# A change to a kernel

A Trainium2 kernel in raw Bass. Each change is traced through the code before it is run; then its result is given, and at the end why.

## The inputs

From the reference program:

~~~python
D_MODEL = 1024
BATCH = 1
SEQ = 2048
DEPTH = 1
CTX_LEN = 256
GRID_W = 64
EXPAND = 2
MIX_WIDTH = EXPAND * D_MODEL
HGRN_WIDTH = MIX_WIDTH // 2
FOURIER_WIDTH = MIX_WIDTH - HGRN_WIDTH
HGRN_HEAD_DIM = 128
HGRN_HEADS = HGRN_WIDTH // HGRN_HEAD_DIM
FOURIER_GROUPS = 4
FOURIER_GROUP_DIM = FOURIER_WIDTH // FOURIER_GROUPS
IN_WIDTH = 5 * HGRN_WIDTH + 2 * FOURIER_WIDTH
CHUNK = 32
POS_BASE = 10000.0
EPS = 1e-6
F_MIN = 1e-6
kernel_name = "hybrid_hgrn2_fnet_prefix"
F32 = jnp.float32
_drawn_inputs = setup_inputs
def setup_inputs(seed: int = 0) -> dict:
    key = jax.random.key(seed)
    ks = jax.random.split(key, 14)
    d = D_MODEL
    nrm = lambda k, s: jax.random.normal(k, s, dtype=F32)
    return {
        "x": nrm(ks[0], (BATCH, SEQ, d)),
        "c": nrm(ks[1], (BATCH, d)),
        "ctx": nrm(ks[2], (BATCH, CTX_LEN, d)),
        "c_ctx": nrm(ks[3], (d,)),
        "norm_w": 1.0 + 0.02 * nrm(ks[4], (DEPTH, d)),
        "w_ada": 0.5 * d ** -0.5 * nrm(ks[5], (DEPTH, d, 3 * d)),
        "b_ada": 0.01 * nrm(ks[6], (DEPTH, 3 * d)),
        "w_in": d ** -0.5 * nrm(ks[7], (DEPTH, d, IN_WIDTH)),
        "lower_bounds": 1.0 + 0.1 * nrm(ks[8], (2, DEPTH, HGRN_WIDTH)),
        "hgrn_norm_w": 1.0 + 0.02 * nrm(ks[9], (DEPTH, HGRN_WIDTH)),
        "w_fourier": FOURIER_GROUP_DIM ** -0.5 * nrm(ks[10], (DEPTH, FOURIER_GROUPS, FOURIER_GROUP_DIM, FOURIER_GROUP_DIM)),
        "b_fourier": 0.01 * nrm(ks[11], (DEPTH, FOURIER_WIDTH)),
        "w_out": MIX_WIDTH ** -0.5 * nrm(ks[12], (DEPTH, MIX_WIDTH, d)),
        "final_norm_w": 1.0 + 0.02 * nrm(ks[13], (d,)),
    }
def setup_inputs(seed=0):
    import zlib
    import numpy as np
    out = dict(_drawn_inputs(seed))
    spreads = {}
    factors = {'ctx': 51.148,
     'c_ctx': 64.0,
     'norm_w': 8.0,
     'b_ada': 8.0,
     'hgrn_norm_w': 27.864,
     'b_fourier': 51.017,
     'final_norm_w': 7.815}
    for name, (base, spread) in spreads.items():
        noise = np.random.default_rng([zlib.crc32(name.encode()), seed]).standard_normal(out[name].shape)
        drawn = base * np.exp(spread * noise) if base else spread * noise
        out[name] = __import__('jax').numpy.asarray(drawn.astype(out[name].dtype))
    for name, factor in factors.items():
        out[name] = (out[name] * factor).astype(out[name].dtype)
    return out
~~~

## The kernel

This version passes the check below. Parts that the changes do not touch are left out, as marked.

~~~python
from contextlib import ExitStack
from dataclasses import dataclass
import concourse.bass as bass
import numpy as np
from concourse import mybir
from concourse.alu_op_type import AluOpType as ALU
F32 = mybir.dt.float32
F32R = mybir.dt.float32r
U8 = mybir.dt.uint8
ACT = mybir.ActivationFunctionType
AX = mybir.AxisListType
P = 128
D = 1024
SEQ = 2048
CTX = 256
GRID_W = 64
KT = D // P
HEADS = 8
HG = HEADS * P
FG = 4
FC = 256
FW = FG * FC
MIX = HG + FW
NT = SEQ // P
GRP = 512
# ... lines 26 to 30 left out
DMA = 16
def mm3(nc, out, st_hi, st_lo, mv_hi, mv_lo, start, stop):
    nc.tensor.matmul(out, st_hi, mv_hi, start=start, stop=False)
    nc.tensor.matmul(out, st_hi, mv_lo, start=False, stop=False)
    return nc.tensor.matmul(out, st_lo, mv_hi, start=False, stop=stop)
# ... lines 36 to 41 left out
def wait_count(engine, sem, n):
    if n > 0:
        engine.wait_ge(sem, n)
# ... lines 45 to 48 left out
        self.nc, self.stage, self.stack, self.sems = nc, stage, ExitStack(), []
# ... lines 50 to 53 left out
    def clear(self, pool, but=()):
# ... lines 55 to 60 left out
    def at(self, name, shape, offset, dt=F32):
        return self.nc.alloc_sbuf_tensor_at(f"{self.stage}_{name}", shape, dt, offset=offset)
# ... lines 63 to 67 left out
    def sem(self, name):
        s = self.stack.enter_context(self.nc.semaphore(f"{self.stage}_{name}"))
        self.sems.append(s)
        return s
# ... lines 72 to 83 left out
KB = 1024
WORK = 78 * KB
HALF_LINE = 64
# ... lines 87 to 106 left out
def front(nc, block, r, work, spare, bank, x_rows, ctx_rows, w_ada, w_in, conds, b_ada, b_ada_cols, norm_w_cols, bounds_cols, row_codes, col_code, masks_in,
# ... lines 108 to 117 left out
    EVENS, ODDS = 3, 2
    EVEN_N, ODD_N = (HALF + 2) // EVENS, HALF // ODDS
    E_STEPS, STEPS = EVENS * KT, (EVENS + ODDS) * KT
    FILLS = [*((0, f) for f in range(KT + 1)), (1, KT), *((1, f) for f in range(KT)), (2, KT), (2, 0), (3, KT), *((2, f) for f in range(1, KT))]
    WAVE_FILL = len(FILLS)
    FIRST_FILL = WAVE_FILL + (EVENS + ODDS) * FG
    UNITS = 3 * NG
    LAST_FILL = FIRST_FILL + UNITS
# ... lines 126 to 169 left out
    mid_rows = r.at("mid_rows", [FG, HALF + 2], spare)
    mid_low_rows = r.at("mid_low_rows", [FG, HALF + 2], spare + 4160)
    mid_half = r.at("mid_half", [FG, QUART + 1], spare + 8320)
    mid_st = r.at("mid_st", [MID_K, HALF], spare + 4160, F32R)
# ... lines 174 to 186 left out
    bias, nw = r.at("bias", [P, 2 * KT], little + 128), r.at("nw", [P, KT], little + 192)
# ... lines 188 to 203 left out
    w_here, gate_bias_in, gate_out = (r.sem(n) for n in ("w_here", "gate_bias_in", "gate_out"))
    w_gate_in = [r.sem(f"w_gate_in{k}") for k in range(KT)]
    stored = [r.sem(f"stored{i}") for i in range(2)]
# ... lines 207 to 216 left out
    (row_set, mid_folded, mid_cleared, mid_high_done, mid_ready, summed, paired, w_folded, w_high_done, w_low_done, token_high_done, token_low_done, step_done,
     mid_copied, mid_stored) = (r.sem(n) for n in (
         "row_set", "mid_folded", "mid_cleared", "mid_high_done", "mid_ready", "summed", "paired", "w_folded", "w_high_done", "w_low_done", "token_high_done",
         "token_low_done", "step_done", "mid_copied", "mid_stored"))
    w_raw_here = [r.sem(f"w_raw_here{i}") for i in range(4)]
    token_here = [r.sem(f"token_here{i}") for i in range(4)]
# ... lines 223 to 228 stand in the diff
        return odd, j, k
    def wait_step(engine, s):
        odd, j, k = step_of(s)
        if odd and k == KT - 1:
# ... lines 233 to 235 left out
    def slot(s):
        odd = s >= E_STEPS
        return token_hi[odd][s % 4], token_raw[odd][s % 4], token_lo[odd][s % 4]
    def loaded_columns(s):
        odd, j, k = step_of(s)
        return ODD_N if odd else min(EVEN_N, HALF - j * EVEN_N)
    @block.gpsimd
    def _(pool):
# ... lines 244 to 262 left out
        pool.tensor_copy(mid_half[:, GRP:GRP + 1], mid_rows[:, GRP:GRP + 1]).then_inc(mid_folded, 1)
        pool.wait_ge(mid_folded, 2)
        pool.tensor_tensor(mid_rows[:, 0:GRP], mid_rows[:, 0:GRP], mid_rows[:, HALF:GRP:-1], ALU.subtract).then_inc(mid_folded, 1)
        pool.wait_ge(mid_folded, 3)
# ... lines 267 to 273 stand in the diff
    @block.sync
    def _(sp):
# ... lines 276 to 296 left out
        def load_tokens(s):
            odd, j, k = step_of(s)
# ... lines 299 to 362 left out
    def _(v):
# ... lines 364 to 428 left out
        def fold_wave_weights(k):
# ... lines 430 to 435 left out
            left, right = w_raw[k % 4][:, :, 1:P], w_raw[k % 4][:, :, 2 * P - 1:P:-1]
# ... lines 437 to 439 left out
            nc.vector.tensor_tensor(w_fold[k][:, :, 1:P], left, right, ALU.add).then_inc(w_folded, 1)
        def wave_weights_low(k):
            v.wait_ge(w_high_done, k + 1)
            nc.vector.tensor_tensor(w_mid[:, k, FG:2 * FG], w_raw[k % 4][:, :, P], w_mid[:, k, 0:FG].bitcast(F32), ALU.subtract)
            nc.vector.tensor_tensor(w_low[k][:], w_fold[k][:], w_high[k][:].bitcast(F32), ALU.subtract).then_inc(w_low_done, 1)
        def odd_weights_low(k):
# ... lines 446 to 454 stand in the diff
            n = loaded_columns(s)
            v.wait_ge(token_high_done, s + 1)
            if not odd and n < EVEN_N:
                nc.vector.tensor_copy(high[:, n:EVEN_N], h_hi[2][:, k, 0:EVEN_N - n])
                nc.vector.tensor_copy(low[:, n:EVEN_N], h_lo[2][:, k, 0:EVEN_N - n])
            nc.vector.tensor_tensor(low[:, 0:n], whole[:, 0:n], high[:, 0:n].bitcast(F32), ALU.subtract).then_inc(token_low_done, 1)
# ... lines 461 to 569 left out
    def _(act):
# ... lines 571 to 585 left out
        def modulate_rows(g):
            for k in range(KT):
# ... lines 588 to 590 left out
                nc.scalar.activation(tmp[e % TMP][:], bank[4 + e % 4][:], ACT.Identity, scale=mod_mul[:, k, 0:1],
                                     bias=mod_add[:, k, 0:1]).then_inc(modulated, 1)
# ... lines 593 to 621 left out
        def odd_weights_high(k):
            wait_step(act, E_STEPS - KT + k)
            nc.scalar.activation(w_high[k][:], w_odd[k][:], ACT.Copy).then_inc(w_high_done, 1)
        def tokens_high(s):
            n = loaded_columns(s)
            act.wait_ge(token_here[s % 4], (s // 4 + 1) * DMA)
            nc.scalar.activation(slot(s)[0][:, 0:n], slot(s)[1][:, 0:n], ACT.Copy).then_inc(token_high_done, 1)
# ... lines 629 to 635 stand in the diff
            nc.scalar.activation(mid_out[:], ps_mid, ACT.Copy).then_inc(mid_copied, 1)
            act.wait_ge(mid_copied, j + 1)
            act.dma_start(waves_mid[:, j * EVEN_N:(j + 1) * EVEN_N], mid_out[:]).then_inc(mid_stored, DMA)
        def evacuate_wave(turn, group):
            odd = turn >= EVENS
# ... lines 641 to 776 left out
        def turn_rows(g, first=0, end=KT):
# ... lines 778 to 985 left out
BASE = 8
MID = BASE // 2
LEVELS = (BASE, 16, 32, 64)
# ... lines 989 to 1015 left out
def heads(nc, block, r, front_room, work, spare, bank, handed, w_in, one_minus_lb, ident, masks, h_hi, h_lo, states, value_rows, scratch, o_rows):
    PROD, OPS, GATED, CHAIN, TOT = 8, 6, 7, 5, 5
    KEYS_T, INC, OUT = 6, 7, 8
    BANK_OF = (1, 2, 2, 2)
    PARTS = [slice(at, at + 32) for at in range(0, P, 32)]
# ... lines 1021 to 1029 left out
    FIRST_UNIT = [NG * n for n in FIRST_PIECE]
    RAW = work
    HC, VALUES, QUERY_W, GATE_W, OUT_ROWS, LITTLE = (work + HALF_LINE + i * KB for i in (60, 44, 28, 8, 24, 76))
# ... lines 1033 to 1064 left out
    w_here = r.sem("w_here")
    hi_done, lo_done = r.sem("hi_done"), r.sem("lo_done")
    proj_done, proj_copied = r.sem("proj_done"), r.sem("proj_copied")
    proj_stored = [r.sem(f"proj_stored{b}") for b in range(2)]
# ... lines 1069 to 1115 left out
        at = 2 * GRP // BASE - 2 * GRP // b
# ... lines 1117 to 1161 left out
        def turn(h, first=0):
            for j, (name, head) in list(enumerate(PIECES_OF[h]))[first:]:
                wait_count(pool, lo_done, FIRST_PIECE[h] + j)
                pool.dma_start(raw[:], w_view[:, :, bass.ds(PIECES[name][0] + head * P, P)]).then_inc(w_here, DMA)
# ... lines 1166 to 1173 left out
        for sem in handed.stored:
# ... lines 1175 to 1177 left out
        turn(0, first=1)
# ... lines 1179 to 1224 left out
        def turn(h, last):
            if h:
                start_state(h)
            for g in range(NG):
                if g == NG - 1 and last:
                    break
                if g < NG - 1:
                    load(h, g + 1, after=NG * h + g)
                else:
                    for b in range(2):
                        wait_count(sp, proj_stored[b], (FIRST_UNIT[h] // 2 + 6) * DMA)
                    load(h + 1, 0, after=NG * h + g)
# ... lines 1237 to 1400 left out
        def turn(h, last):
            for g in range(NG):
                step(h, g, last)
# ... lines 1404 to 1407 left out
    def _(v):
# ... lines 1409 to 1575 left out
        def turn(h, last):
            for g in range(NG):
                step(h, g, last)
# ... lines 1579 to 1590 left out
    return Leaving(product=product, proj_done=proj_done, proj_copied=proj_copied, proj_stored=proj_stored, key_t_copied=key_t_copied,
                   o_copied=o_copied, o_stored=o_stored, w_here=w_here, all_products=PROD * NG * HEADS,
                   all_units=FIRST_UNIT[HEADS], units_of_head=FIRST_UNIT[1], steps=NG * HEADS,
                   outputs=outputs, rows_out=rows_out, chain=chain)
HALF, QUART = SEQ // 2, SEQ // 4
TAIL_ROOM = 207 * KB + 256
SPARE = 12 * KB
MID_AT = 32
MID_K = 2 * MID_AT + FG
QT = QUART // P
def wave_tables():
    t, m = np.arange(QUART, dtype=np.int64)[:, None], np.arange(QUART, dtype=np.int64)[None, :]
# ... lines 1603 to 1611 stand in the diff
    chan = np.stack([np.cos(ang), np.sin(ang)]) / np.sqrt(SEQ * FC)
    last = np.zeros((FG, FC, FG))
    last[np.arange(FG), :, np.arange(FG)] = (-1.0) ** c / np.sqrt(SEQ * FC)
    by_row = lambda m: m.reshape(len(m), FC // P, P, -1).transpose(2, 0, 1, 3).reshape(P, -1)
    sign = (-1.0) ** np.arange(QUART)
    return (tab.reshape(-1, P, QUART).transpose(1, 0, 2).astype(np.float32),
# ... lines 1618 to 1624 stand in the diff
    F_FIRST = 6
    FOLD, SMALL_W, TAB = 0, 64 * KB + HALF_LINE, 80 * KB + 2 * HALF_LINE
    PARTS, ROWS, LITTLE = 144 * KB + 2 * HALF_LINE, 176 * KB + 3 * HALF_LINE, 204 * KB + 3 * HALF_LINE
# ... lines 1628 to 1636 stand in the diff
    halves = [at(f"halves{i}", [P, QUART + 1], FOLD + 4 * u_slot + 2112 * i) for i in range(2)]
    fold_hi, fold_lo = (at(n, [P, SEQ], FOLD + HALF_LINE + 33280 + 8 * KB * i, F32R) for i, n in enumerate(("fold_hi", "fold_lo")))
    fold = at("fold", [P, SEQ], FOLD + HALF_LINE + 33280 + 16 * KB)
    mid_st = at("mid_st", [MID_K, HALF], FOLD + HALF_LINE + 33280 + 24 * KB, F32R)
# ... lines 1641 to 1645 left out
    w = at("w", [P, CC, FC], SMALL_W + 4 * KB)
    cw = at("cw", [P, FC], SMALL_W + 6 * KB)
    cw_hi, cw_lo = (at(n, [P, 2, FC], SMALL_W + HALF_LINE + (8 + 4 * i) * KB, F32R) for i, n in enumerate(("cw_hi", "cw_lo")))
# ... lines 1649 to 1656 stand in the diff
    raw_sign = at("raw_sign", [P, QT, 2], LITTLE + 2 * KB + 32)
    mid_in = at("mid_in", [P, 1], LITTLE + 2 * KB + 352)
    mid_col = at("mid_col", [FG, 1], LITTLE + 2 * KB + 384)
    b_cols = at("b_cols", [P, FW // P], LITTLE + 2 * KB + 64)
    def w_slot(k):
        return FOLD + HALF_LINE + (k - KT) * 8 * KB if k >= KT else TAB + (2 * TAB_PLACE[k // 2] + k % 2) * 8 * KB
    w_hi = [at(f"w_hi{k}", [P, D], w_slot(k), F32R) for k in range(2 * KT)]
    w_raw, w_lo = ([at(f"{n}{k}", [P, D], w_slot(k) + 4 * KB, dt) for k in range(2 * KT)] for n, dt in (("w_raw", F32), ("w_lo", F32R)))
# ... lines 1665 to 1670 stand in the diff
    a_hi = [at(f"a_hi{i}", [P, KT, P], A_PLACE[i], F32R) for i in range(2)]
    a_raw, a_lo = ([at(f"{n}{i}", [P, KT, P], A_PLACE[i] + 4 * KB, dt) for i in range(2)] for n, dt in (("a_raw", F32), ("a_lo", F32R)))
    x = [at(f"x{b}", [P, D], ROWS + 4 * KB * b) for b in range(2)]
# ... lines 1674 to 1680 left out
    ps_y = bank[0:4]
    ps_p, ps_w = ([bank[i][:].rearrange("p (t n) -> p t n", t=2) for i in banks] for banks in ((4, 5, 7, 6), (6, 7)))
    ps_mid_w = ps_w[1][0:FG, 1, :]
    ps_top = bank[4]
    ps_o = [bank[6:8], bank[4:6], bank[0:2]]
    ps_t = [bank[2 + i][:].rearrange("p (k n) -> p k n", n=P) for i in range(2)]
    def sems(*names):
        return (r.sem(n) for n in names)
    chan_here, small_here = sems("chan_here", "small_here")
    u_here = [r.sem(f"u_here{b}") for b in range(2)]
# ... lines 1691 to 1708 stand in the diff
        "summed", "squared", "reduced", "rooted", "inverted", "scaled", "gated", "turned", "a_hi_done", "a_lo_done", "a_used")
# ... lines 1710 to 1728 stand in the diff
        return 4 * m + A_ORDER.index(a) + 1
    F_SPLITS = [*((t, 0, F_FIRST) for t in range(3)), *((t, F_FIRST, KT) for t in range(3)), *((t, 0, KT) for t in range(3, NT))]
    def f_set(t):
        return t if t < 3 else (t - 3) % 2
    def f_split(t, first_k):
# ... lines 1734 to 1740 stand in the diff
            pool.wait_ge(left.product[d], left.all_products)
        pool.memset(eps[:], EPS).then_inc(eps_set, 1)
        def load_w(k):
            pool.dma_start(w_raw[k][:], w_view[k]).then_inc(w_here[k], DMA)
        pool.wait_ge(fold_lo_done, 4 * FG)
# ... lines 1746 to 1753 left out
        for a in A_ORDER:
            pool.wait_ge(y_done, y_turn(M_LAST, a))
            load_w(2 * a)
            load_w(2 * a + 1)
        pool.wait_ge(out_stored[1], 2 * DMA)
        r.clear(pool, but=LATE)
# ... lines 1760 to 1789 stand in the diff
                sp.dma_start(o[d][b][:], o_rows[d][tok, :]).then_inc(o_here[b], DMA)
            sp.dma_start(ga[b][:], gate_a[:, tok].rearrange("(h p) t -> p h t", p=P)).then_inc(o_here[b], DMA)
        def load_x(t):
            tok, b = slice(t * P, (t + 1) * P), t % 2
            sp.dma_start(x[b][:], x_rows[tok, :]).then_inc(x_here[b], DMA)
# ... lines 1795 to 1804 left out
        sp.dma_start(mid_col[:], middle_col).then_inc(mid_here, DMA)
# ... lines 1806 to 1808 left out
        for d in range(2):
            sp.wait_ge(left.product[d], left.all_products)
# ... lines 1811 to 1819 stand in the diff
                if n + 2 < FG:
                    sp.wait_ge(fold_lo_done, 4 * (n + 1))
                    load_u(n + 2)
                sp.wait_ge(cw_done, 2 * n + 2)
# ... lines 1824 to 1842 stand in the diff
            sp.wait_ge(stored[c], FG * DMA)
        for n in range(3, 6):
            sp.wait_ge(f_hi_done, n - 2)
# ... lines 1846 to 1868 left out
    def _(v):
        def fold_again(n, a):
            src, op = u[a // 2][n % 2], (ALU.add, ALU.subtract, ALU.subtract, ALU.add)[a]
# ... lines 1872 to 1883 left out
            if a == 2:
# ... lines 1885 to 1889 left out
                nc.vector.tensor_tensor(out[:, EIGHTH + 1:QUART], half[:, 1:EIGHTH], half[:, QUART - 1:EIGHTH:-1],
                                        ALU.add).then_inc(fold_done, 1)
                return
            nc.vector.tensor_tensor(out, src[:, 0:QUART], src[:, HALF:QUART:-1], op).then_inc(fold_done, 1)
            if a == 3:
                v.wait_ge(fold_done, 5 * n + 4)
# ... lines 1896 to 1902 stand in the diff
            nc.vector.tensor_tensor(tab_lo[a][:], tab_raw[a][:], tab_hi[a][:].bitcast(F32), ALU.subtract).then_inc(table_lo_done, 1)
        def split_cw_low(n, i):
# ... lines 1905 to 1907 left out
            nc.vector.tensor_tensor(cw_lo[:, i], ps_w[i][:, 0, :], cw_hi[:, i].bitcast(F32), ALU.subtract).then_inc(cw_lo_done, 1)
        def split_middle_low(n):
            v.wait_ge(mid_hi_done, n + 1)
            wait_count(v, top_done, 2 * n)
            nc.vector.tensor_tensor(mid_lo[0:1, :], ps_w[0][0:1, 0, :], mid_hi[0:1, :].bitcast(F32), ALU.subtract).then_inc(mid_lo_done, 1)
        def split_p_low(n, f):
            a, t = f // 2, f % 2 * 2
            v.wait_ge(p_hi_done, 8 * n + f + 1)
            nc.vector.tensor_tensor(p_lo[a][:, t:t + 2, :], ps_p[f % 4], p_hi[a][:, t:t + 2, :].bitcast(F32),
# ... lines 1917 to 1941 stand in the diff
            if k >= KT:
                nc.vector.tensor_tensor(w_lo[k][:], w_raw[k][:], w_hi[k][:].bitcast(F32), ALU.subtract).then_inc(w_lo_done, 1)
# ... lines 1944 to 1949 stand in the diff
            v.wait_ge(f_hi_done, n + 1)
            nc.vector.tensor_tensor(f_lo[s][:, first:end, :], f_raw[s][:, first:end, :], f_hi[s][:, first:end, :].bitcast(F32),
                                    ALU.subtract).then_inc(f_lo_done, 1)
# ... lines 1953 to 2038 left out
        for n in range(FG):
# ... lines 2040 to 2055 left out
            combine(n, 0, 0)
            if last:
# ... lines 2058 to 2064 stand in the diff
                for i in range(2):
                    split_cw_low(n + 1, i)
# ... lines 2067 to 2086 stand in the diff
        for j in range(12, 16):
            split_w_low(j)
# ... lines 2089 to 2094 stand in the diff
        add_directions(2)
        reduce_squares(2)
        scale_heads(2)
        v.wait_ge(rows_here, 4 * DMA)
# ... lines 2099 to 2104 stand in the diff
            add_codes(t)
            if t == NT - 1:
# ... lines 2107 to 2118 left out
    @block.scalar
    def _(act):
# ... lines 2121 to 2127 stand in the diff
            nc.scalar.activation(tab_hi[a][:], tab_raw[a][:], ACT.Copy).then_inc(table_hi_done, 1)
        def split_cw_high(n, i):
# ... lines 2130 to 2139 left out
            nc.scalar.activation(cw_hi[:, i], ps_w[i][:, 0, :], ACT.Copy).then_inc(cw_hi_done, 1)
        def split_p_high(n, f):
            a, t = f // 2, f % 2 * 2
            act.wait_ge(p_done, 8 * n + f + 1)
            nc.scalar.activation(p_hi[a][:, t:t + 2, :], ps_p[f % 4], ACT.Copy).then_inc(p_hi_done, 1)
# ... lines 2145 to 2157 stand in the diff
            if k >= KT:
                nc.scalar.activation(w_hi[k][:], w_raw[k][:], ACT.Copy).then_inc(w_hi_done, 1)
            else:
                nc.scalar.activation(w_hi[k][:], w_raw[k][:], ACT.Copy, scale=hn[:, k:k + 1]).then_inc(w_hi_done, 1)
# ... lines 2162 to 2168 stand in the diff
            wait_count(act, reduced, t)
            nc.scalar.activation(work[:], o[0][t % 2][:], ACT.Square).then_inc(squared, 1)
        def root(t):
            act.wait_ge(reduced, t + 1)
            nc.scalar.activation(stat[:, 1, :], stat[:, 0, :], ACT.Sqrt, scale=1.0 / P, bias=eps[:, 0:1]).then_inc(rooted, 1)
# ... lines 2174 to 2250 left out
        act.wait_ge(hn_here, DMA)
        split_w_high(8)
# ... lines 2253 to 2259 stand in the diff
        for n in range(3, 6):
            split_f_high(n)
# ... lines 2262 to 2289 left out
    def _(pe):
        def channel_weights(n):
# ... lines 2292 to 2296 left out
            for i in range(2):
                for half in (slice(0, P), slice(P, FC)):
                    for k in range(CC):
                        done = nc.tensor.matmul(ps_w[i][:, 0, half], chan[:, i, k, :], w[:, k, half],
                                                start=k == 0, stop=k == CC - 1)
                if i:
                    for half in (slice(0, P), slice(P, FC)):
                        for k in range(CC):
                            done = nc.tensor.matmul(ps_mid_w[:, half], chan_mid[:, n, k, :], w[:, k, half],
                                                    start=k == 0, stop=k == CC - 1)
                done.then_inc(cw_done, 1)
        def middle(n):
# ... lines 2309 to 2314 left out
        def channels(n):
            if n:
                pe.wait_ge(top_copied, 2 * n)
            for f in range(8):
# ... lines 2319 to 2324 left out
                for t in range(2):
                    tile = f % 2 * 2 + t
                    at = slice(a * QUART + tile * P, a * QUART + (tile + 1) * P)
                    done = mm3(nc, ps_p[f % 4][:, t, :], fold_hi[:, at], fold_lo[:, at],
                               cw_hi[:, a // 2, :], cw_lo[:, a // 2, :], True, a >= 2)
                    if a < 2:
                        at = slice((1 - a) * QUART + tile * P, (1 - a) * QUART + (tile + 1) * P)
                        done = nc.tensor.matmul(ps_p[f % 4][:, t, :], mid_st[:, at], mid_w[:], start=False, stop=True)
                done.then_inc(p_done, 1)
        def waves(n, c):
            m = 2 * n + c
            ch = slice(c * P, (c + 1) * P)
            pe.wait_ge(mid_lo_done, n + 1)
            signs = sign_row[0:1, :].rearrange("p (o n) -> p o n", o=1).to_broadcast([1, EIGHTH // 2, 2])
            ones = sign_row[0:1, 0:1].to_broadcast([1, 2])
            for a in A_ORDER:
# ... lines 2341 to 2361 stand in the diff
                pe.wait_ge(top_copied, m)
            for t in range(QT // 2):
                nc.tensor.matmul(ps_top[:, 0:2], p_hi[0][:, t, ch], sign_cols[:, t, :], start=t == 0, stop=False)
# ... lines 2365 to 2449 left out
def program(nc, x, ctx, w_ada, b_ada, w_in, w_fourier, w_out, final_norm_w, conds, b_ada_cols, norm_w_cols, bounds_cols,
# ... lines 2451 to 2456 left out
    middle, middle_col = scratch("middle", (2 * FG, HALF)), scratch("middle_col", (FG, 1))
    tokens = [scratch(f"token_{name}", (D, HALF)) for name in ("sums", "differences")]
    waves_even, waves_odd, waves_mid = scratch("waves_even", (FG * P, HALF + 2)), scratch("waves_odd", (FG * P, HALF)), scratch("waves_mid", (2 * FG, HALF + 2))
    o_rows = [scratch(f"head_out{d}", (SEQ, HG)) for d in range(2)]
    pieces = {name: scratch(f"piece_{name}", (HG, SEQ)) for name in PIECES}
    y_f = scratch("fourier_out", (FW, SEQ))
    with Room(nc, "all") as r, Room(nc, "head") as heads_room:
        ident = r.sb("ident", [P, P])
        r.sb("lead", [P, HALF_LINE], U8)
        base = r.slab("room", TAIL_ROOM)
        spare = r.slab("spare", SPARE)
        pair_stored = [r.sem(f"pair_stored{i}") for i in range(2)]
        mid_here = r.sem("mid_here")
        bank = [r.ps(f"bank{i}") for i in range(8)]
# ... lines 2471 to 2476 left out
        with nc.Block() as block:
            with Room(nc, "front") as front_room:
                handed = front(nc, block, front_room, work, spare, bank, x[0], ctx[0], w_ada, w_in, conds, b_ada, b_ada_cols, norm_w_cols,
                               bounds_cols, row_codes, col_code, masks_in, ident, masks, one_minus_lb, base, h_hi, h_lo, states,
                               value_rows, tokens, waves_even, waves_odd, waves_mid, middle, middle_col, pair_stored,
                               mid_here, pieces, gate_row)
# ... lines 2483 to 2489 stand in the diff
            @block.gpsimd
            def _(pool):
                for sem in (*late, *pair_stored, mid_here):
# ... lines 2493 to 2500 left out
        return np.concatenate([np.sin(angle), np.cos(angle)], axis=-1).astype(np.float32)
    return code(SEQ // GRID_W), code(GRID_W)
AS_GIVEN = ["x", "ctx", "w_ada", "b_ada", "w_in", "w_fourier", "w_out", "final_norm_w"]
def kernel(**inputs):
# ... lines 2505 to 2508 left out
    tables, chan_tables, sign_cols, sign_row = wave_tables()
# ... lines 2510 to 2528 left out
~~~

## The check

Each version is built for the chip and then run in the instruction-level simulator with its race detector on. The run must end, and the outputs must be finite and agree with the reference within bounds. A version can fail by a data race, a semaphore race, a deadlock, NaN or inf, wrong values, a read of memory that it has not written, or a refusal by the build. The simulator fills memory that was never written with NaN and refuses most reads of bytes that still belong to an earlier tile.

## Change 1, to the kernel above

~~~diff
--- before.py
+++ after.py
@@ -223,6 +223,9 @@
     w_view = w_in[0].rearrange("(k p) n -> p k n", p=P)
     token_rows = value_rows.rearrange("(t p) n -> p t n", p=P)
     PAIRS = 2 * KT
+    def by_parity(dst, src):
+        return ((dst[:, 0:GRP].rearrange("p (two m) -> p two m", two=2), src[:, 0:GRP].rearrange("p (m two) -> p two m", two=2)),
+                (dst[:, GRP:HALF], src[:, GRP:HALF]))
     def step_of(s):
         odd = s >= E_STEPS
         j, k = divmod(s - E_STEPS if odd else s, KT)
@@ -267,7 +270,7 @@
         pool.tensor_tensor(mid_rows[:, GRP:GRP + W], mid_half[:, 0:W], mid_half[:, GRP:W:-1], ALU.add)
         pool.tensor_tensor(mid_rows[:, GRP + W:HALF], mid_half[:, 0:W], mid_half[:, GRP:W:-1], ALU.subtract)
         pool.memset(mid_st[:].bitcast(F32), 0.0).then_inc(mid_cleared, 1)
-        pool.wait_ge(mid_ready, 1)
+        pool.wait_ge(mid_ready, 2)
         pool.dma_start(middle[0:FG, :], mid_st[0:FG, :].bitcast(F32)).then_inc(mid_here, DMA)
         pool.dma_start(middle[FG:2 * FG, :], mid_st[2 * MID_AT:2 * MID_AT + FG, :].bitcast(F32)).then_inc(mid_here, DMA)
         pool.dma_start(middle_col, mid_half[:, W:W + 1]).then_inc(mid_here, DMA)
@@ -446,9 +449,10 @@
             v.wait_ge(w_high_done, KT + k + 1)
             nc.vector.tensor_tensor(w_low[k][:], w_odd[k][:], w_high[k][:].bitcast(F32), ALU.subtract).then_inc(w_low_done, 1)
         def mid_rows_low():
-            v.wait_ge(mid_high_done, 2)
-            nc.vector.tensor_tensor(mid_st[2 * MID_AT:2 * MID_AT + FG, :], mid_rows[:, 0:HALF], mid_st[0:FG, :].bitcast(F32),
-                                    ALU.subtract).then_inc(mid_ready, 1)
+            v.wait_ge(mid_high_done, 4)
+            low, high = (by_parity(mid_st[at:at + FG, :], mid_rows) for at in (2 * MID_AT, 0))
+            for (dst, src), (rounded, _) in zip(low, high):
+                nc.vector.tensor_tensor(dst, src, rounded.bitcast(F32), ALU.subtract).then_inc(mid_ready, 1)
         def tokens_low(s):
             odd, j, k = step_of(s)
             high, whole, low = slot(s)
@@ -629,7 +633,8 @@
         def mid_rows_high():
             act.wait_ge(mid_cleared, 1)
             for i in range(2):
-                nc.scalar.activation(mid_st[i * MID_AT:i * MID_AT + FG, :], mid_rows[:, 0:HALF], ACT.Copy).then_inc(mid_high_done, 1)
+                for dst, src in by_parity(mid_st[i * MID_AT:i * MID_AT + FG, :], mid_rows):
+                    nc.scalar.activation(dst, src, ACT.Copy).then_inc(mid_high_done, 1)
         def evacuate_middle(j):
             wait_step(act, KT * j + KT - 1)
             wait_count(act, mid_stored, j * DMA)
@@ -1603,9 +1608,10 @@
     turn = lambda k: 2 * np.pi * (t * k % SEQ) / SEQ
     fours = [t[:QUART // 2] * (4 * m[:, :QUART // 2] + 2 * i) % SEQ * (2 * np.pi / SEQ) for i in range(2)]
     cos_even, sin_even = (np.concatenate([f(x) for x in fours], axis=1) for f in (np.cos, np.sin))
-    cos_odd, sin_odd = np.cos(turn(2 * m + 1)), np.sin(turn(2 * m + 1))
+    odds = [turn(2 * m + 1)[i::2, :QUART // 2] for i in range(2)]
+    cos_odd, sin_odd = (np.concatenate([f(x) for x in odds], axis=1) for f in (np.cos, np.sin))
     sin_even[0, QUART // 2:] = (-1.0) ** m[0, :QUART // 2]
-    sin_odd[0] = (-1.0) ** m[0]
+    sin_odd[0, :QUART // 2] = (-1.0) ** m[0, :QUART // 2]
     tab = np.concatenate([cos_even, sin_even, cos_odd, sin_odd])
     c = np.arange(FC, dtype=np.int64)
     ang = 2 * np.pi * (c[:, None] * c[None, :P] % FC) / FC
@@ -1618,7 +1624,7 @@
             np.concatenate([by_row(chan), by_row(last)], axis=1).astype(np.float32),
             np.broadcast_to(sign.reshape(QT, P).T[:, :, None], (P, QT, 2)).astype(np.float32),
             sign[None, :].astype(np.float32))
-def tail(nc, block, r, heads_room, base, bank, left, ident, tables_in, chan_in, sign_cols_in, sign_row_in, w_fourier, b_cols_in, waves_even, waves_odd, middle, middle_col, gate_f, gate_a, y_f,
+def tail(nc, block, r, heads_room, base, spare, bank, left, ident, tables_in, chan_in, sign_cols_in, sign_row_in, w_fourier, b_cols_in, waves_even, waves_odd, middle, middle_col, gate_f, gate_a, y_f,
          x_rows, row_codes, col_code, w_out, o_rows, gate_row, hgrn_cols_in, final_norm_w, out_rows):
     CC = FC // P
     H = D // 2
@@ -1628,9 +1634,9 @@
     TAB_PLACE = (0, 2, 1, 3)
     def at(name, shape, offset, dt=F32):
         return r.at(name, shape, base + offset, dt)
-    TIMES = (QT // 2, QT, QT // 2, QT)
-    tab_hi = [at(f"tab_hi{a}", [P, TIMES[a], QUART], TAB + 16 * KB * TAB_PLACE[a], F32R) for a in range(4)]
-    tab_raw, tab_lo = ([at(f"{n}{a}", [P, TIMES[a], QUART], TAB + 16 * KB * TAB_PLACE[a] + 8 * KB, dt) for a in range(4)]
+    TIMES = QT // 2
+    tab_hi = [at(f"tab_hi{a}", [P, TIMES, QUART], TAB + 16 * KB * TAB_PLACE[a], F32R) for a in range(4)]
+    tab_raw, tab_lo = ([at(f"{n}{a}", [P, TIMES, QUART], TAB + 16 * KB * TAB_PLACE[a] + 8 * KB, dt) for a in range(4)]
                        for n, dt in (("tab_raw", F32), ("tab_lo", F32R)))
     u_slot = 4160
     u = [[at(f"u{i}{b}", [P, HALF + 1], FOLD + (2 * b + i) * u_slot) for b in range(2)] for i in range(2)]
@@ -1649,8 +1655,8 @@
     p_hi = [at(f"p_hi{a}", [P, QT, FC], PARTS + 4 * KB * a, F32R) for a in range(4)]
     p_lo = [at(f"p_lo{a}", [P, QT, FC], PARTS + 16 * KB + 4 * KB * a, F32R) for a in range(4)]
     sine = at("sine", [P, 2, QUART], ROWS)
-    y = at("y", [P, SEQ], ROWS + 4 * KB)
-    g = [at(f"g{c}", [P, SEQ], ROWS + (12 + 8 * c) * KB) for c in range(CC)]
+    y = [at(f"y{c}", [P, SEQ], ROWS + (4 + 16 * c) * KB) for c in range(CC)]
+    mixed = at("mixed", [P, 2, QUART], ROWS + 12 * KB)
     raw_sign_row, sign_row = at("raw_sign_row", [1, 2], LITTLE + 2 * KB + 288), at("sign_row", [1, 2], LITTLE + 2 * KB + 320, F32R)
     mid_hi, mid_lo = (at(n, [1, FC], LITTLE + i * KB, F32R) for i, n in enumerate(("mid_hi", "mid_lo")))
     sign_cols = at("sign_cols", [P, QT, 2], LITTLE + 2 * KB, F32R)
@@ -1665,6 +1671,7 @@
     F_SETS = (SMALL_W, SMALL_W + 8 * KB, ROWS)
     f_hi = [at(f"f_hi{i}", [P, KT, P], F_SETS[i], F32R) for i in range(3)]
     f_raw, f_lo = ([at(f"{n}{i}", [P, KT, P], F_SETS[i] + 4 * KB, dt) for i in range(3)] for n, dt in (("f_raw", F32), ("f_lo", F32R)))
+    f_gate = [r.at(f"f_gate{i}", [P, KT, P], spare + i * 4 * KB) for i in range(3)]
     o = [[at(f"o{d}{b}", [P, D], PARTS + (8 * b + 4 * d) * KB) for b in range(2)] for d in range(2)]
     ga = [at(f"ga{b}", [P, HEADS, P], PARTS + (16 + 4 * b) * KB) for b in range(2)]
     A_PLACE = (PARTS + 24 * KB, F_SETS[1])
@@ -1691,18 +1698,18 @@
     mid_w_cleared, mid_cleared, mid_here = sems("mid_w_cleared", "mid_cleared", "mid_here")
     w_four_here = r.sem("w_four_here")
     table_here = [r.sem(f"table_here{a}") for a in range(4)]
-    g_here, stored = ([r.sem(f"{n}{c}") for c in range(CC)] for n in ("g_here", "stored"))
+    stored = [r.sem(f"stored{c}") for c in range(CC)]
     half_done = r.sem("half_done")
     once_done, fold_done, fold_hi_done, fold_lo_done, set_once = sems("once_done", "fold_done", "fold_hi_done", "fold_lo_done", "set_once")
     table_hi_done, table_lo_done, signs_ready = sems("table_hi_done", "table_lo_done", "signs_ready")
     cw_done, cw_copied, cw_hi_done, cw_lo_done, mid_done, mid_hi_done, mid_lo_done = sems(
         "cw_done", "cw_copied", "cw_hi_done", "cw_lo_done", "mid_done", "mid_hi_done", "mid_lo_done")
     p_done, p_hi_done, p_lo_done = sems("p_done", "p_hi_done", "p_lo_done")
-    y_done, sine_copied, combined, top_done, top_copied, y_gated = sems("y_done", "sine_copied", "combined", "top_done", "top_copied", "y_gated")
+    y_done, sine_copied, odd_mixed, combined, top_done, top_copied = sems("y_done", "sine_copied", "odd_mixed", "combined", "top_done", "top_copied")
     w_here = [r.sem(f"w_here{k}") for k in range(2 * KT)]
     w_hi_done, w_lo_done = sems("w_hi_done", "w_lo_done")
     f_here = [r.sem(f"f_here{i}") for i in range(3)]
-    f_hi_done, f_lo_done, f_used = sems("f_hi_done", "f_lo_done", "f_used")
+    f_gated, f_hi_done, f_lo_done, f_used = sems("f_gated", "f_hi_done", "f_lo_done", "f_used")
     o_here, x_here, out_stored = ([r.sem(f"{n}{b}") for b in range(2)] for n in ("o_here", "x_here", "out_stored"))
     rows_here, hn_here, eps_set = sems("rows_here", "hn_here", "eps_set")
     summed, squared, reduced, rooted, inverted, scaled, gated, turned, a_hi_done, a_lo_done, a_used = sems(
@@ -1710,19 +1717,23 @@
     coded, products_used, residual, row_squared, row_rooted, row_inverted, finished = sems(
         "coded", "products_used", "residual", "row_squared", "row_rooted", "row_inverted", "finished")
     mean_ready = r.sem("mean_ready")
-    LATE = (left.w_here, *w_here, *f_here, f_hi_done, f_lo_done, f_used, *o_here, *x_here, *out_stored, summed, squared, reduced, rooted, inverted, scaled,
+    LATE = (left.w_here, *w_here, *f_here, f_gated, f_hi_done, f_lo_done, f_used, *o_here, *x_here, *out_stored, summed, squared, reduced, rooted, inverted, scaled,
             gated, turned, a_hi_done, a_lo_done, a_used, coded, products_used, residual, row_squared, row_rooted, row_inverted,
             finished, mean_ready)
     small = ((raw_sign, sign_cols_in), (raw_sign_row, sign_row_in[:, 0:2]), (b_cols, b_cols_in))
     w_view = w_out[0].rearrange("(k p) n -> k p n", p=P)
     W_ORDER = [*range(KT, 2 * KT), 0, 1, 4, 5, 2, 3, 6, 7]
     A_ORDER = (0, 2, 1, 3)
-    TABLE_AT = (0, QT, QT // 2, 2 * QT)
+    TABLE_AT = (0, QT, QT // 2, QT + QT // 2)
     EIGHTH = QUART // 2
     M_LAST = 2 * FG - 1
     by_head = lambda ap: ap.rearrange("p (h n) -> p h n", h=HEADS)
     def array(ap, a):
         return ap[:, a * QUART:(a + 1) * QUART]
+    def in_order(ap, a):
+        return ap.rearrange("p (two m) -> p two m", two=2) if a % 2 else ap
+    def of_time(ap, a):
+        return ap.rearrange("p (m two) -> p two m", two=2) if a % 2 else ap
     def a_set(t):
         return 1 if t == NT - 1 else 0
     def y_turn(m, a):
@@ -1734,7 +1745,7 @@
         return F_SPLITS.index((t, first_k, F_FIRST if first_k == 0 and t < 3 else KT)) + 1
     def f_landed(n):
         t = F_SPLITS[n][0]
-        return sum(f_set(s) == f_set(t) for s, _, _ in F_SPLITS[:n + 1]) * DMA
+        return sum(f_set(s) == f_set(t) for s, _, _ in F_SPLITS[:n + 1]) * 2 * DMA
     @block.gpsimd
     def _(pool):
         for d in range(2):
@@ -1760,30 +1771,25 @@
         heads_room.clear(pool, but=LATE)
     @block.sync
     def _(sp):
-        def pieces_stored(n):
-            heads_done = 2 * n + 2
-            for sem in left.proj_stored:
-                sp.wait_ge(sem, min(left.units_of_head * heads_done, left.all_units) // 2 * DMA)
         def load_u(n):
             group = slice(n * P, (n + 1) * P)
             sp.dma_start(u[0][n % 2][:], waves_even[group, 0:HALF + 1]).then_inc(u_here[n % 2], DMA)
             sp.dma_start(u[1][n % 2][:, 0:HALF], waves_odd[group, :]).then_inc(u_here[n % 2], DMA)
         def load_w(n):
             sp.dma_start(w[:], w_fourier[n * FC:(n + 1) * FC, :].rearrange("(c p) d -> p c d", p=P)).then_inc(w_four_here, DMA)
-        def load_g(n, c):
-            at = n * FC + c * P
-            sp.dma_start(g[c][:], gate_f[at:at + P, :]).then_inc(g_here[c], DMA)
         def store_y(n, c):
-            at = n * FC + c * P
-            sp.wait_ge(y_gated, 2 * n + c + 1)
-            sp.dma_start(y_f[at:at + P, :], g[c][:]).then_inc(stored[c], DMA)
+            at, m = n * FC + c * P, 2 * n + c
+            sp.wait_ge(combined, 2 * m + 2)
+            sp.wait_ge(top_copied, m + 1)
+            sp.dma_start(y_f[at:at + P, :], y[c][:]).then_inc(stored[c], DMA)
         def load_table(a):
-            sp.dma_start(tab_raw[a][:], tables_in[:, TABLE_AT[a]:TABLE_AT[a] + TIMES[a]]).then_inc(table_here[a], DMA)
+            sp.dma_start(tab_raw[a][:], tables_in[:, TABLE_AT[a]:TABLE_AT[a] + TIMES]).then_inc(table_here[a], DMA)
         def load_f(n):
             t, first, end = F_SPLITS[n]
             s = f_set(t)
-            sp.dma_start(f_raw[s][:, first:end, :], y_f[first * P:end * P, t * P:(t + 1) * P].rearrange("(k p) t -> p k t", p=P)
-                         ).then_inc(f_here[s], DMA)
+            for dst, src in ((f_raw[s], y_f), (f_gate[s], gate_f)):
+                sp.dma_start(dst[:, first:end, :], src[first * P:end * P, t * P:(t + 1) * P].rearrange("(k p) t -> p k t", p=P)
+                             ).then_inc(f_here[s], DMA)
         def load_o(t):
             tok, b = slice(t * P, (t + 1) * P), t % 2
             for d in range(2):
@@ -1811,9 +1817,6 @@
         for dst, src in small:
             sp.dma_start(dst[:], src).then_inc(small_here, DMA)
         load_table(3)
-        pieces_stored(0)
-        for c in range(CC):
-            load_g(0, c)
         load_u(1)
         for n in range(FG):
             if n < FG - 1:
@@ -1824,19 +1827,18 @@
                 load_w(n + 1)
             else:
                 sp.wait_ge(p_done, 8 * FG)
+                for sem in left.proj_stored:
+                    sp.wait_ge(sem, left.all_units // 2 * DMA)
                 for c in range(CC):
                     sp.wait_ge(stored[c], (FG - 1) * DMA)
                 load_f(0)
                 load_f(1)
             for c in range(CC):
                 store_y(n, c)
-                if n < FG - 1:
-                    sp.wait_ge(stored[c], (n + 1) * DMA)
-                    pieces_stored(n + 1)
-                    load_g(n + 1, c)
         sp.wait_ge(top_done, 2 * FG)
         for d in range(2):
             sp.wait_ge(left.o_stored[d], left.steps * DMA)
+        sp.wait_ge(stored[0], FG * DMA)
         load_f(2)
         load_o(0)
         for c in range(CC):
@@ -1896,7 +1898,8 @@
                 nc.vector.tensor_copy(out[:, 0:1], src[:, QUART:QUART + 1]).then_inc(fold_done, 1)
         def split_fold_low(n, a):
             v.wait_ge(fold_hi_done, 4 * n + a + 1)
-            nc.vector.tensor_tensor(array(fold_lo, a), array(fold, a), array(fold_hi, a).bitcast(F32), ALU.subtract).then_inc(fold_lo_done, 1)
+            into, rounded = in_order(array(fold_lo, a), a), in_order(array(fold_hi, a), a)
+            nc.vector.tensor_tensor(into, of_time(array(fold, a), a), rounded.bitcast(F32), ALU.subtract).then_inc(fold_lo_done, 1)
         def split_table_low(i):
             a = A_ORDER[i]
             v.wait_ge(table_hi_done, i + 1)
@@ -1917,25 +1920,28 @@
                                     ALU.subtract).then_inc(p_lo_done, 1)
         def combine(n, c, odd):
             m = 2 * n + c
+            out, bias = y[c], b_cols[:, m:m + 1]
             v.wait_ge(sine_copied, 2 * m + odd + 1)
             v.wait_ge(y_done, y_turn(m, odd))
-            wait_count(v, y_gated, m)
+            wait_count(v, stored[c], n * DMA)
             cos, sin = ps_y[odd], sine[:, odd, :]
             if odd:
-                nc.vector.tensor_tensor(y[:, 1:HALF:2], cos[:], sin, ALU.subtract)
-                nc.vector.tensor_tensor(y[:, SEQ - 1:HALF:-2], cos[:], sin, ALU.add).then_inc(combined, 1)
+                wait_count(v, combined, 2 * m)
+                nc.vector.tensor_tensor(mixed[:, 0, :], cos[:], sin, ALU.subtract)
+                nc.vector.tensor_tensor(mixed[:, 1, :], cos[:], sin, ALU.add).then_inc(odd_mixed, 1)
+                v.wait_ge(odd_mixed, m + 1)
+                (less_0, less_1), (more_0, more_1) = ([mixed[:, i, j * EIGHTH:(j + 1) * EIGHTH] for j in range(2)] for i in range(2))
+                nc.vector.scalar_tensor_tensor(out[:, 1:QUART:2], less_0, bias, less_1, ALU.add, ALU.add)
+                nc.vector.scalar_tensor_tensor(out[:, HALF + 1:HALF + QUART:2], less_0, bias, less_1, ALU.add, ALU.subtract)
+                nc.vector.scalar_tensor_tensor(out[:, SEQ - 1:SEQ - QUART:-2], more_0, bias, more_1, ALU.add, ALU.add)
+                nc.vector.scalar_tensor_tensor(out[:, HALF - 1:HALF - QUART:-2], more_0, bias, more_1, ALU.add, ALU.subtract).then_inc(combined, 1)
             else:
-                below = y[:, 0:HALF].rearrange("p (m two s) -> p two m s", two=2, s=2)[:, :, :, 0]
-                nc.vector.tensor_tensor(below, cos[:].rearrange("p (two m) -> p two m", two=2),
-                                        sin.rearrange("p (two m) -> p two m", two=2), ALU.subtract)
-                nc.vector.tensor_tensor(y[:, SEQ - 2:HALF:-4], cos[:, EIGHTH:], sin[:, EIGHTH:], ALU.add)
-                nc.vector.tensor_tensor(y[:, SEQ - 4:HALF:-4], cos[:, 1:EIGHTH], sin[:, 1:EIGHTH], ALU.add).then_inc(combined, 1)
-        def gate_y(n, c):
-            m = 2 * n + c
-            v.wait_ge(combined, 2 * m + 2)
-            v.wait_ge(top_copied, m + 1)
-            v.wait_ge(g_here[c], (n + 1) * DMA)
-            nc.vector.scalar_tensor_tensor(g[c][:], y[:], b_cols[:, m:m + 1], g[c][:], ALU.add, ALU.mult).then_inc(y_gated, 1)
+                below = out[:, 0:HALF].rearrange("p (m two s) -> p two m s", two=2, s=2)[:, :, :, 0]
+                nc.vector.scalar_tensor_tensor(below, cos[:].rearrange("p (two m) -> p two m", two=2), bias,
+                                               sin.rearrange("p (two m) -> p two m", two=2), ALU.add, ALU.subtract)
+                nc.vector.scalar_tensor_tensor(out[:, SEQ - 2:HALF:-4], cos[:, EIGHTH:], bias, sin[:, EIGHTH:], ALU.add, ALU.add)
+                nc.vector.scalar_tensor_tensor(out[:, SEQ - 4:HALF:-4], cos[:, 1:EIGHTH], bias, sin[:, 1:EIGHTH], ALU.add,
+                                               ALU.add).then_inc(combined, 1)
         def split_w_low(j):
             k = W_ORDER[j]
             v.wait_ge(w_hi_done, j + 1)
@@ -1944,6 +1950,11 @@
             else:
                 nc.vector.scalar_tensor_tensor(w_lo[k][:], w_raw[k][:], hn[:, k:k + 1], w_hi[k][:].bitcast(F32),
                                                ALU.mult, ALU.subtract).then_inc(w_lo_done, 1)
+        def gate_f_part(n):
+            t, first, end = F_SPLITS[n]
+            s = f_set(t)
+            v.wait_ge(f_here[s], f_landed(n))
+            nc.vector.tensor_tensor(f_raw[s][:, first:end, :], f_raw[s][:, first:end, :], f_gate[s][:, first:end, :], ALU.mult).then_inc(f_gated, 1)
         def split_f_low(n):
             t, first, end = F_SPLITS[n]
             s = f_set(t)
@@ -2058,7 +2069,6 @@
                 split_w_low(4)
                 split_w_low(5)
             combine(n, 0, 1)
-            gate_y(n, 0)
             if not last:
                 for a in range(4):
                     split_fold_low(n + 1, a)
@@ -2067,20 +2077,24 @@
             else:
                 split_w_low(6)
                 split_w_low(7)
+                gate_f_part(0)
+                gate_f_part(1)
             combine(n, 1, 0)
             if last:
                 split_f_low(0)
                 split_f_low(1)
             combine(n, 1, 1)
-            gate_y(n, 1)
         v.wait_ge(hn_here, DMA)
         split_w_low(8)
+        gate_f_part(2)
         split_w_low(9)
         split_f_low(2)
         add_directions(0)
         split_w_low(10)
         reduce_squares(0)
         split_w_low(11)
+        for n in range(3, 6):
+            gate_f_part(n)
         scale_heads(0)
         for n in range(3, 6):
             split_f_low(n)
@@ -2089,6 +2103,7 @@
         gate_heads(0)
         split_heads_low(0)
         add_directions(1)
+        gate_f_part(6)
         reduce_squares(1)
         scale_heads(1)
         split_f_low(6)
@@ -2099,6 +2114,7 @@
         for t in range(NT):
             if t + 1 < NT:
                 if t and t + 3 < NT:
+                    gate_f_part(t + 6)
                     split_f_low(t + 6)
                 gate_heads(t + 1)
                 split_heads_low(t + 1)
@@ -2121,7 +2137,7 @@
         def split_fold_high(n, a):
             act.wait_ge(fold_done, 5 * n + (a + 1 if a < 3 else 5))
             wait_count(act, p_done, 8 * n)
-            nc.scalar.activation(array(fold_hi, a), array(fold, a), ACT.Copy).then_inc(fold_hi_done, 1)
+            nc.scalar.activation(in_order(array(fold_hi, a), a), of_time(array(fold, a), a), ACT.Copy).then_inc(fold_hi_done, 1)
         def split_table_high(i):
             a = A_ORDER[i]
             act.wait_ge(table_here[a], DMA)
@@ -2145,13 +2161,16 @@
         def copy_sine(n, c, odd):
             m = 2 * n + c
             act.wait_ge(y_done, y_turn(m, 2 + odd))
-            wait_count(act, combined, 2 * m)
+            if odd:
+                wait_count(act, odd_mixed, m)
+            else:
+                wait_count(act, combined, max(2 * m - 1, 0))
             nc.scalar.activation(sine[:, odd, :], ps_y[2 + odd][:], ACT.Copy).then_inc(sine_copied, 1)
         def copy_top(n, c):
             m = 2 * n + c
             act.wait_ge(top_done, m + 1)
-            wait_count(act, y_gated, m)
-            nc.scalar.activation(y[:, HALF:HALF + 1], ps_top[:, 0:1], ACT.Copy).then_inc(top_copied, 1)
+            wait_count(act, stored[c], n * DMA)
+            nc.scalar.activation(y[c][:, HALF:HALF + 1], ps_top[:, 0:1], ACT.Identity, bias=b_cols[:, m:m + 1]).then_inc(top_copied, 1)
         def split_w_high(j):
             k = W_ORDER[j]
             act.wait_ge(w_here[k], DMA)
@@ -2162,7 +2181,7 @@
         def split_f_high(n):
             t, first, end = F_SPLITS[n]
             s = f_set(t)
-            act.wait_ge(f_here[s], f_landed(n))
+            act.wait_ge(f_gated, n + 1)
             nc.scalar.activation(f_hi[s][:, first:end, :], f_raw[s][:, first:end, :], ACT.Copy).then_inc(f_hi_done, 1)
         def square(t):
             act.wait_ge(summed, t + 1)
@@ -2253,7 +2272,6 @@
         split_w_high(9)
         split_f_high(2)
         split_w_high(10)
-        act.wait_ge(stored[0], FG * DMA)
         square(0)
         split_w_high(11)
         root(0)
@@ -2341,21 +2359,18 @@
                 pe.wait_ge(p_lo_done, 8 * n + 2 * a + 2)
                 if n == 0 and c == 0:
                     pe.wait_ge(table_lo_done, A_ORDER.index(a) + 1)
-                if m:
-                    pe.wait_ge(combined, 2 * m - 1 if a in (0, 2) else 2 * m)
-                if a % 2:
-                    for t in range(QT):
-                        done = mm3(nc, ps_y[a][:], p_hi[a][:, t, ch], p_lo[a][:, t, ch], tab_hi[a][:, t, :], tab_lo[a][:, t, :],
-                                   t == 0, t == QT - 1)
-                else:
-                    for i, out in enumerate((slice(0, EIGHTH), slice(EIGHTH, QUART))):
-                        for t in range(QT // 2):
-                            at = i * QT // 2 + t
-                            done = mm3(nc, ps_y[a][:, out], p_hi[a][:, at, ch], p_lo[a][:, at, ch], tab_hi[a][:, t, out], tab_lo[a][:, t, out],
-                                       t == 0, t == QT // 2 - 1 and (a, i) != (0, 0))
-                        if a == i == 0:
-                            nc.tensor.matmul(ps_y[0][:, out], mid_hi[0:1, ch], signs, start=False, stop=False)
-                            done = nc.tensor.matmul(ps_y[0][:, out], mid_lo[0:1, ch], signs, start=False, stop=True)
+                if m and a % 2:
+                    pe.wait_ge(odd_mixed, m)
+                elif m:
+                    pe.wait_ge(combined, 2 * m - 1)
+                for i, out in enumerate((slice(0, EIGHTH), slice(EIGHTH, QUART))):
+                    for t in range(QT // 2):
+                        at = i * QT // 2 + t
+                        done = mm3(nc, ps_y[a][:, out], p_hi[a][:, at, ch], p_lo[a][:, at, ch], tab_hi[a][:, t, out], tab_lo[a][:, t, out],
+                                   t == 0, t == QT // 2 - 1 and (a, i) != (0, 0))
+                    if a == i == 0:
+                        nc.tensor.matmul(ps_y[0][:, out], mid_hi[0:1, ch], signs, start=False, stop=False)
+                        done = nc.tensor.matmul(ps_y[0][:, out], mid_lo[0:1, ch], signs, start=False, stop=True)
                 done.then_inc(y_done, 1)
             pe.wait_ge(p_lo_done, 8 * n + 8)
             if c:
@@ -2483,7 +2498,7 @@
                 left = heads(nc, block, heads_room, front_room, work, spare, bank, handed, w_in, one_minus_lb, ident, masks, h_hi, h_lo,
                              states, value_rows, pieces, o_rows)
             with Room(nc, "tail") as tail_room:
-                late = tail(nc, block, tail_room, heads_room, base, bank, left, ident, tables, chan_tables, sign_cols, sign_row,
+                late = tail(nc, block, tail_room, heads_room, base, spare, bank, left, ident, tables, chan_tables, sign_cols, sign_row,
                             w_fourier[0].rearrange("g c d -> (g c) d"), b_fourier_cols, waves_even, waves_odd, middle, middle_col,
                             pieces["gate_f"], pieces["gate_a"], y_f, x[0], row_codes, col_code, w_out, o_rows, gate_row, hgrn_cols, final_norm_w, out[0])
         with nc.Block() as block:
~~~

### Trace

1. Hunks in order.
 - `by_parity` added. `mid_rows_high` and `mid_rows_low` now write `mid_st` in two pieces, with `mid_high_done` 4 and `mid_ready` 2.
 - `wave_tables`: the odd tables shrink to 256 rows; `sin_odd[0]` is patched on half its columns.
 - `tail` gains `spare`. `TIMES` is 2 for all tables, and `TABLE_AT` moves.
 - `y` becomes two buffers; `mixed` is new; `g`, `g_here`, `y_gated` go; `f_gate` sits in `spare`; `odd_mixed` and `f_gated` are new.
 - SP stores `y[c]` directly, and `load_f` issues two DMAs.
 - Fold splits reorder odd arrays. `combine` adds the bias. `gate_f_part` gates after reload.
 - ACT waits change, and `stored[0]` before `square(0)` goes. PE uses half loops for every `a`.

2. Middle rows. `by_parity` maps columns 0:512 to (two, 256) and leaves 512:1024 alone. ACT runs i=0,1 with two pieces each: `mid_high_done` = 4, matching `v.wait_ge(mid_high_done, 4)`. DVE increments `mid_ready` twice, matching pool's 2. `rounded` comes from rows 0:4, already permuted, and `src` is read with the same permutation. SBUF inputs start at partition 0 and the output at 64, so the two inputs share a quadrant.

3. Does the tail want that order? For `a`=1 the mid matmul reads `mid_st[:, (1 - a) * QUART + ...]`, columns 0:512, which are the permuted ones; `a`=0 reads 512:1024, untouched. `fold_hi` and `fold_lo` for odd `a` are written through `in_order` from `of_time`, so tiles 0,1 are even times and 2,3 odd times. Rows agree.

4. Tables. `turn(2 * m + 1)[i::2, :256]` gives 256×256 per parity, joined to 256×512. The tables have 2 tiles each: offsets 0, 2, 4, 6 for cos_even, sin_even, cos_odd, sin_odd. `TABLE_AT` = (0, 4, 2, 6) indexes `a` = cos even, cos odd, sin even, sin odd. On PE `at = i * 2 + t` picks parity-i tile t, with `tab_hi[a][:, t, out]` row 128t+p and column half i: time 2(128t+p)+i. Correct.

5. The odd identity. For k→k+1024 the angle grows by πt: even times keep sign, odd times flip. Hence `less_0 + less_1` at k and `less_0 - less_1` at k+1024. For 1024−k, cos gains (−1)^t and sin gains −(−1)^t, so cos−sin becomes `more_0 - more_1`; for 2048−k it is `more_0 + more_1`. Slices: 1..511, 1025..1535, 2047..1537, 1023..513, 256 each, every odd index once. Slot 0 of `a`=3 holds time 512: sin(π/2·(2m+1)) = (−1)^m, and 512 is even, so it must sit in the even half; `sin_odd[0, :QUART // 2]` puts it there.

6. Even outputs: `below` covers 4m+2·two under 1024; the reversed slices have 256 and 255 elements, matching `cos[:, EIGHTH:]` and `cos[:, 1:EIGHTH]`. Index 1024 is from `copy_top`, now with bias by Identity. (`in0` + bias) ∓ sin is the earlier sum, with the bias now added first. Each instruction has only one PSUM tensor input, as the Trainium skill requires of VectorE.

7. PSUM groups. Odd `a` now has two groups in one bank, one after the other. The Trainium skill says a first matmul clears written bits over the bank, not data. The first group is complete before the second starts, so nothing is lost; for `a`=0, the sign matmuls also precede i=1.

8. Reuse of `ps_y` and `sine`. m=1: `a`=0,2 wait `combined` 1, set by the even combine of m=0, the reader of `ps_y[0]` and `sine[:, 0]`. `a`=1,3 wait `odd_mixed` 1, set after both mixes that read `ps_y[1]` and `sine[:, 1]`; `ps_y[3]` was read by the copy which that combine awaited. m=7: 13 and 7. `copy_sine` uses the same numbers. The later four instructions read only `mixed`, guarded by `odd_mixed` m+1 for the read and `combined` 2m for reuse.

9. Does `y[c]` get overwritten while being stored? Both `combine` and `copy_top` wait `stored[c]` n*DMA; n=0 skips, n=3 needs 48. `store_y` waits `combined` 2m+2 and `top_copied` m+1. Only one store per semaphore is in flight.

10. Bias columns are read from `combine(0, 0, 0)` on. That waits for the `a`=0 and `a`=2 turns, and `a`=0's sign matmuls consume `sign_row`, made from `small` data. The exact `small_here` wait is left out; the removed `gate_y` also read `b_cols` without a printed wait.

11. Space. `y0` spans ROWS+4..12 KiB, `mixed` 12..16, `y1` 20..28, exactly to LITTLE. `f_gate` is 3·4096 = 12288 = SPARE. `f_raw[2]` overlaps `y0`; `load_f(2)` now follows `sp.wait_ge(stored[0], FG * DMA)`. `f_hi[2]` overlaps `sine`: ACT waits `f_gated` 3, issued by DVE after the last combine.

12. Removed waits. ACT's `stored[0]` before `square(0)`: ACT is already behind `f_gated` 3, which needs `load_f(2)`, behind `stored[0]`. `pieces_stored` is replaced by the full `proj_stored` count before the first `gate_f` read.

13. Who else holds `spare`? Heads receives it; its use is left out. `load_f(0)` follows `p_done` 32, which passes through tail work on PE, ACT and DVE after their heads instructions, so engine uses there are behind it. A DMA or Pool use cannot be checked here.

14. Reload counts: `f_landed` doubles with two DMAs. n=0 waits 32; n=3 on the same set waits 64 and is issued only after `f_hi_done` 1, past the first wait. `f_gated` order is 0..18, and F_SPLITS has 19 entries; t=12 gives 18. `f_gated` is in LATE; `odd_mixed` is cleared after an output store, past its last waits.

15. Can gating deadlock? `gate_f_part(0)` on DVE needs `load_f(0)`: `p_done` 32 and stores of group 2, all earlier than DVE's position after `combine(3, 0, 1)`. `gate_f_part(2)` needs `top_done` 8 and `stored[0]` 64: `combine(3, 0, 1)` is behind it. `gate_f_part(3..5)` need `f_hi_done` 1..3, produced by `split_f_high(0..2)`. `gate_f_part(6)` needs the release of set 0; tile 0's heads have been split by then. ACT's position of `split_f_high(0)` and of the later ones is left out; an ACT order ahead of DVE's needs would close a cycle, and the printed ones (2 to 5) do not.

16. Weighing: values, counts, spaces and PSUM turns close. The riskiest new access is the `f_gate` write into `spare`, closed as far as printed by `sp.wait_ge(p_done, 8 * FG)`; second is ACT's wait on `f_gated`. No fault follows from the printed lines, so a pass is forecast.

Verdict before the run: it passes the check (chance of passing: 80 in 100).

### Result

The version passed the check. It also gave the right result on a Trainium2 chip.

## Why change 1 passed

A near version failed with a data race:

~~~text
RaceCondition: Single-core race (core 0)
WRITE(tail_mixed_26316) without proper synchronization with prior op READ(tail_mixed_26316) which is DVE instruction #2900, but this WRITE is only synchronized with DVE instructions through #2898.
[cut]
~~~

From that version to this one:

~~~diff
--- before.py
+++ after.py
@@ -1927,4 +1927,5 @@
             cos, sin = ps_y[odd], sine[:, odd, :]
             if odd:
+                wait_count(v, combined, 2 * m)
                 nc.vector.tensor_tensor(mixed[:, 0, :], cos[:], sin, ALU.subtract)
                 nc.vector.tensor_tensor(mixed[:, 1, :], cos[:], sin, ALU.add).then_inc(odd_mixed, 1)
~~~

The place where the change could most easily break is the reuse of `mixed`. There is one `mixed` tile, and each odd `combine` overwrites it while the previous odd `combine` has four instructions that read it, the last of which increments `combined`.

At turn m the m earlier turns, each an even and an odd `combine`, leave `combined` at 2m when the previous odd `combine` ends. `wait_count(v, combined, 2 * m)` therefore holds the first write to `mixed` until that increment.

At c = 1 with n below 3 no other printed wait covers those reads; at c = 0 with n above 0, PE's `p_lo_done` wait may cover them, but DVE's order there is left out. PE waits `odd_mixed` m and `combined` 2m - 1, and ACT's odd copy waits `odd_mixed` m. These reach the previous mix writes and the previous even turn, not the previous reads. `wait_count(v, stored[c], n * DMA)` reaches only `combined` 2m - 2.

The near version lacks just that line, and the message reports a WRITE to `tail_mixed` unsynchronized with a READ that is DVE instruction #2900, synchronized only through #2898. Likely #2898 is the second mix write, which increments `odd_mixed`, and #2900 a following `scalar_tensor_tensor`; the message does not name them.

The rule comes from the message: program order on DVE does not count as ordering. The Trainium skill's measured same-engine case is read-after-write; whether this write-after-read would corrupt on the chip was not run.

The trace in hindsight. Step 8 decided it, with "`combined` 2m for reuse", the very line the near version lacks.
One false phrase stands there: "The later four instructions read only `mixed`". They also read `bias`, the slice `b_cols[:, m:m + 1]`; the `mixed` argument is unaffected.
Step 16 ranked `f_gate` in `spare` as riskiest, and the near failure was in `mixed`.
Steps 10, 13 and 15 rested on left-out lines: the `small_here` wait, the uses of `spare` in heads, and the position of `split_f_high(0)` on ACT. The pass settles these for the checker, and the chip run gave the right result.

To carry over. When a change adds a single scratch tile that one engine both writes and reads each turn, check for a wait on the last reader's increment before the next turn's first write; a count raised by the tile's writer, such as `odd_mixed`, does not cover its readers.
